# A change to a kernel

A Trainium2 kernel in Tile for eight cores. Each change is traced through the code before it is run; then its result is given, and at the end why.

## The inputs

From the reference program:

~~~python
D_MODEL = 1024
BATCH = 1
SEQ = 256
DEPTH = 1
MOBA_HEAD_DIM = 64
MOBA_HEADS = (D_MODEL // 2) // MOBA_HEAD_DIM
MOBA_WIDTH = MOBA_HEADS * MOBA_HEAD_DIM
MOBA_BLOCK = 256
MOBA_TOPK = 3
Q_BLOCK = 128
GLA_HEADS = 4
GLA_VAL_DIM = (D_MODEL // 2) // GLA_HEADS
GLA_KEY_DIM = GLA_VAL_DIM // 2
GLA_VWIDTH = GLA_HEADS * GLA_VAL_DIM
GLA_KWIDTH = GLA_HEADS * GLA_KEY_DIM
GLA_GATE_RANK = 16
GLA_GATE_TAU = 16.0
GLA_CHUNK = 64
MIX_WIDTH = MOBA_WIDTH + GLA_VWIDTH
IN_COLS = 3 * MOBA_WIDTH + 2 * GLA_KWIDTH + 2 * GLA_VWIDTH + GLA_GATE_RANK
D_FF = 256 * ((8 * D_MODEL // 3 + 255) // 256)
CONV_WIDTH = 3
ROPE_THETA = 10000.0
EPS = 1e-6
kernel_name = "hymba_moba_gla_convglu"
_drawn_inputs = setup_float32
def setup_float32(seed: int = 0) -> dict:
    key = jax.random.key(0)
    ks = jax.random.split(key, 16)
    f32 = jnp.float32
    D, L = D_MODEL, DEPTH
    nrm = lambda k, shape, fan: jax.random.normal(k, shape, f32) * (fan ** -0.5)
    return {
        "x": jax.random.normal(ks[0], (BATCH, SEQ, D), f32),
        "attn_norm_g": 1.0 + 0.02 * jax.random.normal(ks[1], (L, D), f32),
        "w_in": nrm(ks[2], (L, D, IN_COLS), D),
        "w_gate_up": nrm(ks[3], (L, GLA_GATE_RANK, GLA_KWIDTH), GLA_GATE_RANK),
        "b_gate": 0.1 * jax.random.normal(ks[4], (L, GLA_KWIDTH), f32),
        "gla_norm_g": 1.0 + 0.02 * jax.random.normal(ks[5], (L, GLA_HEADS, GLA_VAL_DIM), f32),
        "w_out": nrm(ks[6], (L, MIX_WIDTH, D), MIX_WIDTH),
        "ffn_norm_g": 1.0 + 0.02 * jax.random.normal(ks[7], (L, D), f32),
        "w_ffn_up": nrm(ks[8], (L, D, 2 * D_FF), D),
        "conv_w": nrm(ks[9], (L, CONV_WIDTH, 2 * D_FF), CONV_WIDTH),
        "conv_b": 0.02 * jax.random.normal(ks[10], (L, 2 * D_FF), f32),
        "w_ffn_down": nrm(ks[11], (L, D_FF, D), D_FF),
        "final_norm_g": 1.0 + 0.02 * jax.random.normal(ks[12], (D,), f32),
    }
def setup_float32(seed=0):
    import zlib
    import numpy as np
    out = dict(_drawn_inputs(seed))
    spreads = {}
    factors = {'attn_norm_g': 2.83,
     'b_gate': 3.184,
     'gla_norm_g': 6.462,
     'ffn_norm_g': 4.105,
     'conv_b': 4.192,
     'final_norm_g': 2.892}
    for name, (base, spread) in spreads.items():
        noise = np.random.default_rng([zlib.crc32(name.encode()), seed]).standard_normal(out[name].shape)
        drawn = base * np.exp(spread * noise) if base else spread * noise
        out[name] = __import__('jax').numpy.asarray(drawn.astype(out[name].dtype))
    for name, factor in factors.items():
        out[name] = (out[name] * factor).astype(out[name].dtype)
    return out
def setup_inputs():
    return {k: jnp.asarray(v).astype(jnp.bfloat16) for k, v in setup_float32(0).items()}
~~~

## The kernel

This version passes the check below. Lines that stand in the diff are not repeated here, as marked.

~~~python
import numpy as np
import ml_dtypes
import concourse.bass as bass
from concourse import mybir
BF = mybir.dt.bfloat16
F32 = mybir.dt.float32
AF = mybir.ActivationFunctionType
OP = mybir.AluOpType
AX = mybir.AxisListType
RG = [list(range(8))]
S = 256
EPS = 1e-6
FT = [(0, 128), (128, 128), (256, 96)]
def input_shard_spec():
# ... lines 15 to 53 stand in the diff
    with tc.sbuf_pool(name="sb", bufs=1) as P, tc.psum_pool(name="ps", bufs=1) as Q:
        def sb(shape, dt, name):
# ... lines 56 to 231 stand in the diff
        sm = sb([128, 2], F32, "sm")
        pr = sb([128, 384], BF, "pr")
        for i, (a, b) in enumerate(((0, 128), (128, 384))):
            ve.tensor_reduce(mx[:, i:i + 1], sc[:, a:b], AX.X, OP.max)
            ve.tensor_scalar(mx[:, i:i + 1], mx[:, i:i + 1], -0.125, None, OP.mult)
# ... lines 237 to 254 stand in the diff
                j = c if c < 4 else c - 2
                b = 2 * j + r
# ... lines 257 to 285 stand in the diff
        ac.activation(orr[H], om[H, 1, :], AF.Ln, bias=eps[H])
        ac.activation(orr[H], orr[H], AF.Exp, scale=-0.5)
        ve.tensor_tensor(yT[H], og[H], orr[H], OP.mult)
        Y = sb([128, 8, 256], BF, "Y")
        with tc.collective(replica_groups=RG, shared_outs=[Y[:]], sems=1) as cc:
# ... lines 291 to 408 stand in the diff
~~~

## The check

Each version is built for the chip and then run in the instruction-level simulator with its race detector on. The run must end, and the outputs must be finite and agree with the reference within bounds. A version can fail by a data race, a semaphore race, a deadlock, NaN or inf, wrong values, a read of memory that it has not written, or a refusal by the build. The simulator fills memory that was never written with NaN and refuses most reads of bytes that still belong to an earlier tile. Tile gives a tile its slot at its first write; tiles of one tag take their slots in the order in which the code first writes them, while other ready work may be reordered; a deadlock over slots is found when the kernel is built. The race detector takes semaphore waits and drains, with what follows from them, as order. Queue order serves between TensorE's matmuls and transposes, except in the row-tile case below; on another engine it does not order a compute instruction's write after an earlier compute instruction's read, whatever the distance. It also counts as data races, when nothing orders them, two engines on one PSUM bank and 32-partition quadrant, reads included; two matmuls from different row tiles of one tiling mode into one bank and quadrant; and two Pool instructions in which different Q7 cores both read or both write the same 16 partitions, the cores being counted from each operand's start partition. A wait on an engine's compute instruction covers its earlier compute instructions. Most reads of SBUF or PSUM bytes last written under another tensor's name are refused, padding included.

## Change 1, to the kernel above

~~~diff
--- before.py
+++ after.py
@@ -15,39 +15,28 @@
     ax = ("core_a", "core_b", "hbm")
     return {"w_out": (None, None, ax), "w_ffn_down": (None, ax, None)}
 def _consts():
+    bf = ml_dtypes.bfloat16
     p = np.arange(128)[:, None]
     n = np.arange(128)[None, :]
     ident = (p == n).astype(np.float32)
-    mneg = np.where(n <= p, 0.0, -1e30).astype(np.float32)
     dup = (p % 64 == n % 64).astype(np.float32)
-    def gm(par, base, blocks):
-        cols = []
-        for j in blocks:
-            t = 32 * (2 * j + par) + np.arange(32)[None, :]
-            cols.append(np.where(base + p <= t, 0.125, 0.0))
-        return np.concatenate(cols, 1)
-    me = np.concatenate([gm(0, 0, range(4)), gm(0, 128, (2, 3))], 1)
-    mo = np.concatenate([gm(1, 0, range(4)), gm(1, 128, (2, 3))], 1)
-    m = np.arange(32)[None, :]
-    sel0 = ((p % 16 == m % 16) & (m < 16)).astype(np.float32)
-    sel1 = ((p % 16 == m % 16) & (m >= 16)).astype(np.float32)
-    avg = np.full((128, 128), 1.0 / 128, np.float32)
     pos = np.arange(S, dtype=np.float64)[None, :]
     d = np.arange(128)[:, None] % 64
     inv = 1.0 / (10000.0 ** ((d % 32) / 32.0))
     ang = pos * inv
     cs = np.where(p < 64, np.cos(ang), np.where(d < 32, -np.sin(ang), np.sin(ang)))
-    big = np.concatenate([mneg, dup, me, mo, sel0, sel1, avg, cs], 1)
-    blk = np.where(p % 32 == n % 32, 1.0 / 1024, 0.0).astype(np.float32)
-    bf = ml_dtypes.bfloat16
-    return ident.astype(bf), big.astype(bf), blk
+    sel = [(4 * (p % 16) + q == np.arange(64)[None, :]).astype(np.float32) for q in range(4)]
+    k = np.arange(64)
+    blk = np.where(k[:, None] // 4 == k[None, :] // 4, 1.0 / 1024, 0.0).astype(np.float32)
+    return (ident.astype(bf), np.concatenate([dup, cs], 1).astype(bf),
+            np.concatenate(sel, 1).astype(bf), blk)
 def kernel(tc, ins, outs):
     nc = tc.nc
-    ident_np, big_np, blk_np = _consts()
+    ident_np, dcs_np, sel_np, blk_np = _consts()
     ident_d = nc.inline_tensor(ident_np, name="c_ident")
-    big_d = nc.inline_tensor(big_np, name="c_big")
+    dcs_d = nc.inline_tensor(dcs_np, name="c_dcs")
+    sel_d = nc.inline_tensor(sel_np, name="c_sel")
     blk_d = nc.inline_tensor(blk_np, name="c_blk")
-    NB = big_np.shape[1]
     pe, ve, ac, gp, sy = nc.tensor, nc.vector, nc.scalar, nc.gpsimd, nc.sync
     w_in = ins["w_in"][0].rearrange("(k p) c -> p k c", p=128)
     x_d = ins["x"][0]
@@ -56,176 +45,199 @@
             return P.tile(shape, dt, name=name)
         def ps(shape, dt, name, bank):
             return Q.tile(shape, dt, name=name, tag=f"b{bank}")
-        ac.preload_act_table_set("natural_log_exp_and_others")
-        xin = [sb([128, 1024], BF, f"x{i}") for i in range(2)]
-        ident = sb([128, 128], BF, "ident")
-        prm = sb([64, 128], BF, "prm")
-        big = sb([128, NB], BF, "big")
-        for i in range(2):
-            sy.dma_start(out=xin[i][:], in_=x_d[i * 128:(i + 1) * 128, :])
-        ac.dma_start(out=ident[:], in_=ident_d[:])
-        ve.memset(prm[:], 0.0)
-        ac.dma_start(out=prm[0:8, :], in_=ins["attn_norm_g"][0].rearrange("(k p) -> k p", p=128))
         pid = sy.partition_id()
-        wA = sb([128, 8, 128], BF, "wA")
-        gp.memset(wA[:], 0.0)
-        wB = sb([128, 8, 2, 128], BF, "wB")
-        wD = sb([128, 8, 2, 128], BF, "wD")
-        wC = sb([128, 8, 3, 64], BF, "wC")
         o64 = pid * 64
         hh = pid // 2
         oth = (hh * 4 + 1 - pid) * 64
+        xin = [sb([128, 1024], BF, f"x{i}") for i in range(2)]
+        ident = sb([128, 128], BF, "ident")
+        prm = sb([8, 128], BF, "prm")
+        dcs = sb([128, 384], BF, "dcs")
+        wA = sb([128, 8, 128], BF, "wA")
+        for i in range(2):
+            ac.dma_start(out=xin[i][:], in_=x_d[i * 128:(i + 1) * 128, :])
+        ac.dma_start(out=ident[:], in_=ident_d[:])
+        ac.dma_start(out=prm[:], in_=ins["attn_norm_g"][0].rearrange("(k p) -> k p", p=128))
+        ac.preload_act_table_set("natural_log_exp_and_others")
+        ve.memset(wA[:, :, 16:64], 0.0)
+        wB = sb([128, 8, 2, 64], BF, "wB")
+        wD = sb([128, 8, 2, 128], BF, "wD")
+        wC = sb([128, 8, 3, 64], BF, "wC")
+        gup = sb([17, 64], BF, "gup")
         sy.dma_start(out=wA[:, :, 0:16], in_=w_in[:, :, 3072:3088])
         sy.dma_start(out=wA[:, :, 64:128], in_=w_in[:, :, bass.ds(o64 + 2560, 64)])
-        sy.dma_start(out=wB[:, :, 0, 0:64], in_=w_in[:, :, bass.ds(hh * 64 + 1536, 64)])
-        sy.dma_start(out=wB[:, :, 1, 0:64], in_=w_in[:, :, bass.ds(hh * 64 + 1792, 64)])
-        gup = sb([17, 128], BF, "gup")
-        wgu = ins["w_gate_up"][0]
-        bg = ins["b_gate"]
-        sy.dma_start(out=gup[0:16, 0:64], in_=wgu[:, bass.ds(hh * 64, 64)])
-        sy.dma_start(out=gup[16:17, 0:64], in_=bg[:, bass.ds(hh * 64, 64)])
-        sy.dma_start(out=gup[0:16, 64:128], in_=wgu[:, bass.ds(hh * 64, 64)])
-        sy.dma_start(out=gup[16:17, 64:128], in_=bg[:, bass.ds(hh * 64, 64)])
-        sy.dma_start(out=big[:], in_=big_d[:])
+        sy.dma_start(out=gup[0:16, :], in_=ins["w_gate_up"][0][:, bass.ds(hh * 64, 64)])
+        sy.dma_start(out=gup[16:17, :], in_=ins["b_gate"][:, bass.ds(hh * 64, 64)])
+        sy.dma_start(out=wD[:, :, 1, 0:64], in_=w_in[:, :, bass.ds(o64 + 512, 64)])
         sy.dma_start(out=wD[:, :, 0, 0:64], in_=w_in[:, :, bass.ds(o64, 64)])
-        sy.dma_start(out=wD[:, :, 1, 0:64], in_=w_in[:, :, bass.ds(o64 + 512, 64)])
+        sy.dma_start(out=wB[:, :, 0, :], in_=w_in[:, :, bass.ds(hh * 64 + 1536, 64)])
+        sy.dma_start(out=wB[:, :, 1, :], in_=w_in[:, :, bass.ds(hh * 64 + 1792, 64)])
+        sy.dma_start(out=dcs[:], in_=dcs_d[:])
         sy.dma_start(out=wC[:, :, 0, :], in_=w_in[:, :, bass.ds(o64 + 1024, 64)])
         sy.dma_start(out=wC[:, :, 1, :], in_=w_in[:, :, bass.ds(oth + 2048, 64)])
         sy.dma_start(out=wC[:, :, 2, :], in_=w_in[:, :, bass.ds(o64 + 2048, 64)])
-        sy.dma_start(out=prm[8:16, :], in_=ins["ffn_norm_g"][0].rearrange("(k p) -> k p", p=128))
-        ggn = ins["gla_norm_g"].rearrange("o h d -> o (h d)")
-        sy.dma_start(out=prm[16:17, 64:128], in_=ggn[:, bass.ds(o64, 64)])
-        cwf = ins["conv_w"][0]
-        cbf = ins["conv_b"]
-        for h in range(2):
-            for t, (c0, cn) in enumerate(FT):
-                ct = h * 3 + t
-                r = 20 + ct * 4
-                off = pid * 352 + (h * 2816 + c0)
-                sy.dma_start(out=prm[r:r + 3, 0:cn], in_=cwf[:, bass.ds(off, cn)])
-                sy.dma_start(out=prm[r + 3:r + 4, 0:cn], in_=cbf[:, bass.ds(off, cn)])
+        gcol = sb([128, 2], BF, "gcol")
+        ggn = ins["gla_norm_g"].rearrange("o h d -> (h d) o")
+        sy.dma_start(out=gcol[64:128, 0:1], in_=ggn[bass.ds(o64, 64), :])
         xsl = sb([128, 2, 128], BF, "xsl")
         sy.dma_start(out=xsl[:], in_=x_d.rearrange("(i p) d -> p i d", p=128)[:, :, bass.ds(pid * 128, 128)])
         wO = sb([128, 8, 128], BF, "wO")
         wo_d = ins["w_out"][0].rearrange("(s r q) d -> s q r d", s=2, q=64)
         for s in range(2):
             sy.dma_start(out=wO[s * 64:(s + 1) * 64], in_=wo_d[s])
+        sy.dma_start(out=gcol[:, 1:2], in_=ins["ffn_norm_g"].rearrange("o d -> d o")[bass.ds(pid * 128, 128), :])
+        cvr = sb([8, 352], BF, "cvr")
+        sy.dma_start(out=cvr[0:6, :], in_=ins["conv_w"][0].rearrange("j (h c) -> (j h) c", h=2)[:, bass.ds(pid * 352, 352)])
+        sy.dma_start(out=cvr[6:8, :], in_=ins["conv_b"].rearrange("o (h c) -> (o h) c", h=2)[:, bass.ds(pid * 352, 352)])
         wU = sb([128, 8, 2, 352], BF, "wU")
         wu_d = ins["w_ffn_up"][0].rearrange("(k p) (h c) -> p k h c", p=128, h=2)
-        for h in range(2):
-            sy.dma_start(out=wU[:, :, h, :], in_=wu_d[:, :, h, bass.ds(pid * 352, 352)])
+        for k in range(0, 8, 4):
+            for h in range(2):
+                sy.dma_start(out=wU[:, k:k + 4, h, :], in_=wu_d[:, k:k + 4, h, bass.ds(pid * 352, 352)])
         wF = sb([128, 3, 1024], BF, "wF")
         wf_d = ins["w_ffn_down"][0]
-        for t, (c0, cn) in enumerate(FT):
-            sy.dma_start(out=wF[0:cn, t, :], in_=wf_d[c0:c0 + cn, :])
-        blk = sb([128, 128], F32, "blk")
-        sy.dma_start(out=blk[:], in_=blk_d[:])
-        fg = sb([128, 256], BF, "fg")
-        for q in range(4):
-            sy.dma_start(out=fg[32 * q:32 * q + 32, :],
-                         in_=ins["final_norm_g"][q * 256:(q + 1) * 256].partition_broadcast(32))
-        c = 0
-        def bigc(n):
-            nonlocal c
-            c += n
-            return big[:, c - n:c]
-        mneg, dup, mE, mO, sel0, sel1, avg, cs = [bigc(n) for n in (128, 128, 192, 192, 32, 32, 128, 256)]
+        sel = sb([128, 256], BF, "sel")
+        blk = sb([64, 64], F32, "blk")
+        fg = sb([64, 256], BF, "fg")
+        dup, cs = dcs[:, 0:128], dcs[:, 128:384]
+        wrm = sb([128, 512], BF, "wrm")
+        ve.memset(wrm[:], 0.0)
         eps = sb([128, 1], F32, "eps")
         ve.memset(eps[:], EPS)
-        ones = sb([128, 128], BF, "ones")
-        ve.memset(ones[:], 1.0 / 1024)
+        one = sb([128, 128], BF, "one")
+        ve.memset(one[:], 1.0)
+        avg = sb([128, 128], BF, "avg")
+        ve.memset(avg[:], 1.0 / 128)
+        inv1k = sb([128, 1], BF, "inv1k")
+        ve.memset(inv1k[:], 1.0 / 1024)
+        lr = sb([17, 256], BF, "lr")
+        ve.memset(lr[:], 1.0)
+        U = sb([128, 128], BF, "U")
+        gp.affine_select(U[:], one[:], [[1, 128]], OP.is_ge, 0.0, base=0, channel_multiplier=-1)
+        Bm = sb([128, 128], BF, "Bm")
+        gp.affine_select(Bm[:], one[:], [[32, 4], [0, 32]], OP.is_ge, 0.0, base=15, channel_multiplier=-1)
+        Dm = sb([128, 128], BF, "Dm")
+        gp.tensor_tensor(Dm[:], U[:], Bm[:], OP.subtract)
+        c18 = sb([128, 192], BF, "c18")
+        ve.memset(c18[:], 0.125)
+        msk = sb([128, 2, 192], BF, "msk")
+        for r in range(2):
+            gp.affine_select(msk[:, r, 0:128], c18[:, 0:128], [[64, 4], [1, 32]], OP.is_ge, 0.0, base=32 * r,
+                             channel_multiplier=-1)
+            gp.affine_select(msk[:, r, 128:192], c18[:, 0:64], [[64, 2], [1, 32]], OP.is_ge, 0.0, base=32 * r,
+                             channel_multiplier=-1)
+        mneg = sb([128, 128], BF, "mneg")
+        gp.affine_select(mneg[:], wrm[:, 0:128], [[-1, 128]], OP.is_ge, -1e30, base=0, channel_multiplier=1)
         kh = sb([128, 4, 256], BF, "kh")
         gp.memset(kh[:], 0.0)
-        ss = sb([128, 2], F32, "ss")
-        junk = [sb([128, 1024], BF, f"junk{i}") for i in range(2)]
-        ac.activation(junk[0][:], xin[0][:], AF.Square, accum_out=ss[:, 0:1])
-        ve.scalar_tensor_tensor(junk[1][:], xin[1][:], 1.0, xin[1][:], OP.mult, OP.mult, accum_out=ss[:, 1:2])
-        rs = sb([128, 2], F32, "rs")
-        xs = [sb([128, 1024], BF, f"xs{i}") for i in range(2)]
-        xT = sb([128, 8, 256], BF, "xT")
-        prT = sb([128, 64], F32, "prT")
-        pp = ps([128, 64], BF, "pp", 6)
-        for i in range(2):
-            ac.activation(rs[:, i:i + 1], ss[:, i:i + 1], AF.Ln, bias=eps[:], scale=1.0 / 1024)
-            ac.activation(rs[:, i:i + 1], rs[:, i:i + 1], AF.Exp, scale=-0.5)
-            ve.tensor_scalar(xs[i][:], xin[i][:], rs[:, i:i + 1], None, OP.mult)
+        hs = [sb([128, 2, 258], BF, f"hs{t}") for t in range(3)]
+        for t in range(3):
+            gp.memset(hs[t][:, :, 0:2], 0.0)
+        xz = [sb([128, 8, 16, 4], BF, f"xz{a}") for a in range(2)]
+        for a in range(2):
+            gp.memset(xz[a][:], 0.0)
+        def warm(n, bank):
+            w = ps([128, 512], F32, f"wm{nc.next_id()}", bank)
+            for _ in range(n):
+                pe.matmul(w[:], lhsT=wrm[:, 0:128], rhs=wrm[:], start=True, stop=True)
+        warm(5, 5)
         gat = sb([128, 8], F32, "gat")
         pg = ps([128, 8], BF, "pg", 7)
         pe.transpose(pg[:], prm[0:8, :], ident[0:8, 0:8])
         ve.tensor_copy(gat[:], pg[:])
+        ss = sb([128, 2], F32, "ss")
+        rs = sb([128, 2], F32, "rs")
+        junk = sb([128, 1024], BF, "junk")
+        xT = sb([128, 8, 256], BF, "xT")
         pxT = [ps([128, 4, 256], BF, f"pxT{b}", b) for b in range(2)]
         for i in range(2):
             for k in range(8):
-                pe.transpose(pxT[k // 4][:, k % 4, i * 128:(i + 1) * 128], xs[i][:, k * 128:(k + 1) * 128], ident[:])
+                pe.transpose(pxT[k // 4][:, k % 4, i * 128:(i + 1) * 128], xin[i][:, k * 128:(k + 1) * 128], ident[:])
+        for i in range(2):
+            ac.activation(junk[:], xin[i][:], AF.Square, accum_out=ss[:, i:i + 1])
         for k in range(8):
-            if k % 2 == 0:
+            if k in (0, 1, 2, 3, 4, 6):
                 ve.tensor_scalar(xT[:, k, :], pxT[k // 4][:, k % 4, :], gat[:, k:k + 1], None, OP.mult)
             else:
                 ac.activation(xT[:, k, :], pxT[k // 4][:, k % 4, :], AF.Copy, scale=gat[:, k:k + 1])
-        lz = ps([128, 2, 256], F32, "lz", 2)
+        ac.activation(rs[:], ss[:], AF.Ln, bias=eps[:], scale=1.0 / 1024)
+        ac.activation(rs[:], rs[:], AF.Exp, scale=-0.5)
+        rdg = sb([128, 2, 128], BF, "rdg")
+        R_p = ps([128, 256], F32, "R_p", 7)
+        for i in range(2):
+            ve.tensor_scalar(rdg[:, i, :], ident[:], rs[:, i:i + 1], None, OP.mult)
+            pe.matmul(R_p[:, i * 128:(i + 1) * 128], lhsT=one[:], rhs=rdg[:, i, :], start=True, stop=True)
+        R = sb([128, 256], F32, "R")
+        ac.copy(R[:], R_p[:])
+        lz = ps([128, 256], F32, "lz", 2)
         for k in range(8):
-            pe.matmul(lz[:, 0, :], lhsT=wA[:, k, :], rhs=xT[:, k, :], start=(k == 0), stop=(k == 7))
-        lr = sb([17, 256], BF, "lr")
-        ve.memset(lr[:], 1.0)
-        ve.tensor_copy(lr[0:16, :], lz[0:16, 0, :])
-        pe.matmul(lz[:, 1, :], lhsT=gup[:], rhs=lr[:], start=True, stop=True)
-        for s in range(2):
-            gp.tensor_copy(wB[:, :, s, 64:128], wB[:, :, s, 0:64])
+            pe.matmul(lz[:], lhsT=wA[:, k, :], rhs=xT[:, k, :], start=(k == 0), stop=(k == 7))
+        ve.tensor_tensor(lr[0:16, :], lz[0:16, :], R[0:16, :], OP.mult)
+        zn = ps([128, 2, 64], F32, "zn", 7)
+        for i in range(2):
+            pe.matmul(zn[:, i, :], lhsT=lr[:, i * 128:(i + 1) * 128], rhs=gup[:], start=True, stop=True)
+        za = sb([128, 2, 64], F32, "za")
+        ac.activation(za[:], zn[:], AF.Abs)
+        ac.activation(za[:], za[:], AF.Exp, scale=-1.0)
+        ac.activation(za[:], za[:], AF.Ln, bias=1.0)
+        ls = sb([128, 2, 2, 64], BF, "ls")
+        for i in range(2):
+            ve.scalar_tensor_tensor(ls[:, i], zn[:, i].unsqueeze(1).to_broadcast([128, 2, 64]), 0.0,
+                                    za[:, i].unsqueeze(1).to_broadcast([128, 2, 64]), OP.min, OP.subtract)
+        G = ps([128, 2, 256], F32, "G", 1)
+        l0, l1 = [ls[:, i].rearrange("p c d -> p (c d)") for i in range(2)]
+        pe.matmul(G[:, 0, 0:128], lhsT=l0, rhs=U[:], start=True, stop=True)
+        pe.matmul(G[:, 0, 128:256], lhsT=l0, rhs=one[:], start=True, stop=False)
+        pe.matmul(G[:, 0, 128:256], lhsT=l1, rhs=U[:], start=False, stop=True)
+        pe.matmul(G[:, 1, 0:128], lhsT=l0, rhs=Dm[:], start=True, stop=True)
+        pe.matmul(G[:, 1, 128:256], lhsT=l1, rhs=Dm[:], start=True, stop=True)
+        rf = sb([128, 4], F32, "rf")
+        G4 = G[:, 0].rearrange("p (j r t) -> p j r t", j=4, r=2)
+        ve.tensor_scalar(rf[0:64, :], G4[0:64, :, 0, 15], 1.0 / 16, None, OP.mult)
+        ve.tensor_scalar(rf[64:128, :], G4[64:128, :, 1, 15], 1.0 / 16, None, OP.mult)
+        kx = sb([128, 4, 256], BF, "kx")
+        for j in range(4):
+            n = 64 * (j + 1)
+            ac.activation(kx[:, j, 0:n], G[:, 0, 0:n], AF.Exp, bias=rf[:, j:j + 1], scale=-1.0 / 16)
+        qx = sb([128, 256], BF, "qx")
+        ac.activation(qx[:], G[:, 1], AF.Exp, scale=1.0 / 16)
+        for s in (1, 0):
             gp.tensor_copy(wD[:, :, s, 64:96], wD[:, :, s, 32:64])
             gp.tensor_copy(wD[:, :, s, 96:128], wD[:, :, s, 0:32])
-        gqk = ps([128, 2, 256], F32, "gqk", 3)
+        qk = ps([128, 2, 256], F32, "qk", 4)
+        for s in (1, 0):
+            for k in range(8):
+                pe.matmul(qk[:, s, :], lhsT=wD[:, k, s, :], rhs=xT[:, k, :], start=(k == 0), stop=(k == 7))
+        cR = sb([128, 256], F32, "cR")
+        ve.tensor_tensor(cR[:], cs, R[:], OP.mult)
+        q2 = sb([128, 256], BF, "q2")
+        k2 = sb([128, 256], BF, "k2")
+        ve.tensor_tensor(k2[:], qk[:, 1, :], cR[:], OP.mult)
+        ve.tensor_tensor(q2[:], qk[:, 0, :], cR[:], OP.mult)
+        gqk = ps([128, 256], F32, "gqk", 3)
+        for k in range(8):
+            pe.matmul(gqk[:], lhsT=wB[:, k].rearrange("p s c -> p (s c)"), rhs=xT[:, k, :], start=(k == 0), stop=(k == 7))
+        gqs = sb([128, 256], BF, "gqs")
+        ve.tensor_tensor(gqs[:], gqk[:], R[:], OP.mult)
+        gd = ps([128, 2, 256], F32, "gd", 6)
         for s in range(2):
-            for k in range(8):
-                pe.matmul(gqk[:, s, :], lhsT=wB[:, k, s, :], rhs=xT[:, k, :], start=(k == 0), stop=(k == 7))
-        za = sb([128, 256], F32, "za")
-        ac.activation(za[:], lz[:, 1, :], AF.Abs)
-        ac.activation(za[:], za[:], AF.Exp, scale=-1.0)
-        ac.activation(za[:], za[:], AF.Ln, bias=1.0)
-        ls = sb([128, 256], F32, "ls")
-        ve.scalar_tensor_tensor(ls[:], lz[:, 1, :], 0.0, za[:], OP.min, OP.subtract)
-        G = sb([128, 256], F32, "G")
-        ve.tensor_tensor_scan(G[:], ls[:], ls[:], 0.0, OP.add, OP.bypass)
-        G4 = G[:].rearrange("p (j r t) -> p j r t", j=4, r=2)
-        rf = sb([128, 4], F32, "rf")
-        ac.activation(rf[0:64, :], G4[0:64, :, 0, 15], AF.Copy, scale=1.0 / 16)
-        ac.activation(rf[64:128, :], G4[64:128, :, 1, 15], AF.Copy, scale=1.0 / 16)
-        kx = sb([128, 4, 256], BF, "kx")
+            H = slice(64 * s, 64 * s + 64)
+            pe.matmul(gd[:, s, :], lhsT=dup[H, :], rhs=gqs[H, :], start=True, stop=True)
         kT = sb([128, 256], BF, "kT")
-        ve.tensor_copy(kT[:], gqk[:, 1, :])
+        ac.copy(kT[:], gd[:, 1, :])
         for j in range(4):
             n = 64 * (j + 1)
-            ac.activation(kx[:, j, 0:n], G[:, 0:n], AF.Exp, bias=rf[:, j:j + 1], scale=-1.0 / 16)
             ve.tensor_tensor(kh[:, j, 0:n], kx[:, j, 0:n], kT[:, 0:n], OP.mult)
-        qd = sb([128, 8, 32], F32, "qd")
-        G8 = G[:].rearrange("p (b t) -> p b t", t=32)
-        ve.tensor_tensor(qd[:], G8, G8[:, :, 15:16].to_broadcast([128, 8, 32]), OP.subtract)
-        qx = sb([128, 256], BF, "qx")
-        ac.activation(qx[:], qd[:].rearrange("p b t -> p (b t)"), AF.Exp, scale=1.0 / 16)
         qh = sb([128, 256], BF, "qh")
-        ve.tensor_tensor(qh[:], gqk[:, 0, :], qx[:], OP.mult)
-        qk = ps([128, 2, 256], F32, "qk", 4)
-        for s in range(2):
-            for k in range(8):
-                pe.matmul(qk[:, s, :], lhsT=wD[:, k, s, :], rhs=xT[:, k, :], start=(k == 0), stop=(k == 7))
-        q2 = sb([128, 256], BF, "q2")
-        k2 = sb([128, 256], BF, "k2")
-        ve.tensor_tensor(k2[:], qk[:, 1, :], cs, OP.mult)
-        ve.tensor_tensor(q2[:], qk[:, 0, :], cs, OP.mult)
-        kd = ps([128, 256], F32, "kd", 1)
+        ve.tensor_tensor(qh[:], gd[:, 0, :], qx[:], OP.mult)
+        kd = ps([128, 256], F32, "kd", 3)
         pe.matmul(kd[:], lhsT=dup, rhs=k2[:], start=True, stop=True)
         kr = sb([128, 256], BF, "kr")
         ac.copy(kr[:], kd[:])
-        vn_p = ps([128, 2, 192], F32, "vn_p", 5)
-        for i in range(2):
-            for k in range(8):
-                pe.matmul(vn_p[:, i, :], lhsT=xT[:, k, i * 128:(i + 1) * 128],
-                          rhs=wC[:, k].rearrange("p s c -> p (s c)"), start=(k == 0), stop=(k == 7))
-        vn = sb([128, 2, 192], BF, "vn")
-        ve.tensor_copy(vn[:], vn_p[:])
         sc = ps([128, 384], F32, "sc", 0)
-        pe.matmul(sc[:, 0:128], lhsT=ident[:], rhs=mneg, start=True, stop=False)
+        pe.matmul(sc[:, 0:128], lhsT=ident[:], rhs=mneg[:], start=True, stop=False)
         pe.matmul(sc[:, 0:128], lhsT=q2[:, 0:128], rhs=kr[:, 0:128], start=False, stop=True)
-        pe.matmul(sc[:, 256:384], lhsT=ident[:], rhs=mneg, start=True, stop=False)
+        pe.matmul(sc[:, 256:384], lhsT=ident[:], rhs=mneg[:], start=True, stop=False)
         pe.matmul(sc[:, 256:384], lhsT=q2[:, 128:256], rhs=kr[:, 128:256], start=False, stop=True)
         pe.matmul(sc[:, 128:256], lhsT=q2[:, 128:256], rhs=kr[:, 0:128], start=True, stop=True)
         mx = sb([128, 2], F32, "mx")
@@ -237,18 +249,29 @@
             ac.activation(pr[:, a:b], sc[:, a:b], AF.Exp, bias=mx[:, i:i + 1], scale=0.125, accum_out=sm[:, i:i + 1])
             ve.reciprocal(sm[:, i:i + 1], sm[:, i:i + 1])
             ve.tensor_scalar(pr[:, a:b], pr[:, a:b], sm[:, i:i + 1], None, OP.mult)
+        vn_p = ps([128, 2, 192], F32, "vn_p", 5)
+        vn = sb([128, 2, 192], BF, "vn")
+        for a, b in ((0, 1), (1, 3)):
+            for i in range(2):
+                for k in range(8):
+                    pe.matmul(vn_p[:, i, a * 64:b * 64], lhsT=xT[:, k, i * 128:(i + 1) * 128],
+                              rhs=wC[:, k, a:b].rearrange("p s c -> p (s c)"), start=(k == 0), stop=(k == 7))
+                if i == 0:
+                    ve.tensor_scalar(vn[:, i, a * 64:b * 64], vn_p[:, i, a * 64:b * 64], rs[:, i:i + 1], None, OP.mult)
+                else:
+                    ac.activation(vn[:, i, a * 64:b * 64], vn_p[:, i, a * 64:b * 64], AF.Copy, scale=rs[:, i:i + 1])
         pt_p = ps([128, 384], BF, "pt_p", 4)
-        for b, dst in ((0, 0), (1, 1), (2, 2)):
-            pe.transpose(pt_p[:, dst * 128:(dst + 1) * 128], pr[:, b * 128:(b + 1) * 128], ident[:])
+        for b in range(3):
+            pe.transpose(pt_p[:, b * 128:(b + 1) * 128], pr[:, b * 128:(b + 1) * 128], ident[:])
         pt = sb([128, 384], BF, "pt")
         ve.tensor_copy(pt[:], pt_p[:])
         yT = sb([128, 256], BF, "yT")
-        yo = ps([64, 256], F32, "yo", 5)
+        yo = ps([64, 256], F32, "yo", 7)
         pe.matmul(yo[:, 0:128], lhsT=vn[:, 0, 0:64], rhs=pt[:, 0:128], start=True, stop=True)
         pe.matmul(yo[:, 128:256], lhsT=vn[:, 0, 0:64], rhs=pt[:, 128:256], start=True, stop=False)
         pe.matmul(yo[:, 128:256], lhsT=vn[:, 1, 0:64], rhs=pt[:, 256:384], start=False, stop=True)
         ac.copy(yT[0:64, :], yo[:])
-        pA = [ps([128, 192], F32, f"pA{r}", 6 + r) for r in range(2)]
+        pA = [ps([128, 192], F32, f"pA{r}", (2, 6)[r]) for r in range(2)]
         for r in range(2):
             lo = slice(64 * r, 64 * r + 64)
             for c in range(6):
@@ -257,29 +280,31 @@
                 pe.matmul(pA[r][:, c * 32:(c + 1) * 32], lhsT=kh[lo, j, 128 * (c // 4):128 * (c // 4) + 128],
                           rhs=qh[lo, b * 32:(b + 1) * 32], start=True, stop=True)
         AT = sb([128, 6, 2, 32], BF, "AT")
-        for r, m in ((0, mE), (1, mO)):
+        for r in range(2):
             ve.tensor_tensor(AT[:, :, r, :], pA[r][:].rearrange("p (j t) -> p j t", t=32),
-                             m.rearrange("p (j t) -> p j t", t=32), OP.mult)
+                             msk[:, r].rearrange("p (j t) -> p j t", t=32), OP.mult)
         ATf = AT[:].rearrange("p j r t -> p (j r t)")
-        om = ps([128, 2, 256], F32, "om", 3)
+        om = ps([128, 2, 256], F32, "om", 1)
         pe.matmul(om[:, 0, 0:128], lhsT=vn[:, 0, 64:192], rhs=ATf[:, 0:128], start=True, stop=True)
         pe.matmul(om[:, 0, 128:256], lhsT=vn[:, 0, 64:192], rhs=ATf[:, 128:256], start=True, stop=False)
         pe.matmul(om[:, 0, 128:256], lhsT=vn[:, 1, 64:192], rhs=ATf[:, 256:384], start=False, stop=True)
         osq = sb([128, 256], BF, "osq")
         ac.activation(osq[:], om[:, 0, :], AF.Square)
-        pe.matmul(om[:, 1, :], lhsT=avg, rhs=osq[:], start=True, stop=True)
-        pe.transpose(pp[:], prm[:], ident[0:64, 0:64])
-        ve.tensor_copy(prT[:], pp[:])
+        pe.matmul(om[:, 1, :], lhsT=avg[:], rhs=osq[:], start=True, stop=True)
+        gcf = sb([128, 2], F32, "gcf")
+        ve.tensor_copy(gcf[64:128, 0:1], gcol[64:128, 0:1])
         H = slice(64, 128)
+        zr = sb([128, 256], F32, "zr")
         ra = sb([128, 256], F32, "ra")
         rm = sb([128, 256], F32, "rm")
         gs = sb([128, 256], F32, "gs")
-        ac.activation(ra[H], lz[H, 0, :], AF.Abs)
+        ve.tensor_tensor(zr[H], lz[H, :], R[H, :], OP.mult)
+        ac.activation(ra[H], zr[H], AF.Abs)
         ac.activation(ra[H], ra[H], AF.Exp, scale=-1.0)
         ac.activation(ra[H], ra[H], AF.Ln, bias=1.0)
-        ve.scalar_tensor_tensor(rm[H], lz[H, 0, :], 0.0, ra[H], OP.min, OP.subtract)
+        ve.scalar_tensor_tensor(rm[H], zr[H], 0.0, ra[H], OP.min, OP.subtract)
         ac.activation(rm[H], rm[H], AF.Exp)
-        ve.scalar_tensor_tensor(gs[H], lz[H, 0, :], prT[H, 16:17], rm[H], OP.mult, OP.mult)
+        ve.scalar_tensor_tensor(gs[H], zr[H], gcf[H, 0:1], rm[H], OP.mult, OP.mult)
         og = sb([128, 256], F32, "og")
         ve.tensor_tensor(og[H], om[H, 0, :], gs[H], OP.mult)
         orr = sb([128, 256], F32, "orr")
@@ -291,118 +316,151 @@
             (sem,) = cc.sems
             n = cc.remote_dma_broadcast_einops(Y[:], yT[:], remote_sem=sem, repeat="R p f -> S p R f")
             cc.wait_inc(sem, n, acquire=[Y[:]])
-        x1p = ps([128, 256], F32, "x1p", 6)
+        ve.tensor_copy(gcf[:, 1:2], gcol[:, 1:2])
+        for t, (c0, cn) in enumerate(FT):
+            sy.dma_start(out=wF[0:cn, t, :], in_=wf_d[c0:c0 + cn, :])
+        sy.dma_start(out=sel[:], in_=sel_d[:])
+        sy.dma_start(out=blk[:], in_=blk_d[:])
+        sy.dma_start(out=fg[:], in_=ins["final_norm_g"].rearrange("(q j) -> q j", q=4).partition_broadcast(16))
+        x1p = ps([128, 256], F32, "x1p", 5)
         for i in range(2):
             pe.matmul(x1p[:, i * 128:(i + 1) * 128], lhsT=xsl[:, i, :], rhs=ident[:], start=(i == 0), stop=False)
         for r in range(8):
             pe.matmul(x1p[:], lhsT=wO[:, r, :], rhs=Y[:, r, :], start=False, stop=(r == 7))
+        x1g = sb([128, 256], BF, "x1g")
+        for i in range(2):
+            ve.tensor_scalar(x1g[:, i * 128:(i + 1) * 128], x1p[:, i * 128:(i + 1) * 128], gcf[:, 1:2], None, OP.mult)
+        sqs = sb([128, 256], BF, "sqs")
+        ac.activation(sqs[:], x1p[:], AF.Square)
         x1o = sb([128, 256], BF, "x1o")
-        ve.tensor_copy(x1o[:], x1p[:])
+        ac.copy(x1o[:], x1p[:])
+        ssp = ps([128, 2], F32, "ssp", 7)
+        for i in range(2):
+            pe.matmul(ssp[:, i:i + 1], lhsT=sqs[:, i * 128:(i + 1) * 128], rhs=inv1k[:], start=True, stop=True)
+        sso = sb([128, 2], F32, "sso")
+        ve.tensor_copy(sso[:], ssp[:])
         X1 = sb([128, 8, 256], BF, "X1")
-        with tc.collective(replica_groups=RG, shared_outs=[X1[:]], sems=1) as cc:
-            (sem,) = cc.sems
-            n = cc.remote_dma_broadcast_einops(X1[:], x1o[:], remote_sem=sem, repeat="R p f -> S p R f")
-            cc.wait_inc(sem, n, acquire=[X1[:]])
-        for k in range(8):
-            ve.tensor_scalar(wU[:, k], wU[:, k], prT[:, 8 + k:9 + k], None, OP.mult)
-        dg = sb([128, 6, 3, 128], BF, "dg")
-        for ct in range(6):
+        SS = sb([128, 8, 2], F32, "SS")
+        xr = sb([128, 8, 32], BF, "xr")
+        with tc.collective(replica_groups=RG, shared_outs=[X1[:], SS[:], xr[:]], sems=4) as cc:
+            for i in range(2):
+                hh_ = slice(i * 128, (i + 1) * 128)
+                n = cc.remote_dma_broadcast_einops(X1[:, :, hh_], x1g[:, hh_], remote_sem=cc.sems[i], repeat="R p f -> S p R f")
+                cc.wait_inc(cc.sems[i], n, acquire=[X1[:, :, hh_]])
+            n = cc.remote_dma_broadcast_einops(SS[:], sso[:], remote_sem=cc.sems[2], repeat="R p f -> S p R f")
+            cc.wait_inc(cc.sems[2], n, acquire=[SS[:]])
+            n = cc.remote_dma_broadcast_einops(xr[:], x1o[:], remote_sem=cc.sems[3], rearrange="R d (S t) -> S d R t", sizes=dict(t=32))
+            cc.wait_inc(cc.sems[3], n, acquire=[xr[:]])
+        cvT = sb([128, 3, 8], F32, "cvT")
+        cvp = ps([128, 3, 8], BF, "cvp", 6)
+        for t, (c0, cn) in enumerate(FT):
+            pe.transpose(cvp[0:cn, t, :], cvr[:, c0:c0 + cn], ident[0:8, 0:8])
+            ve.tensor_copy(cvT[0:cn, t, :], cvp[0:cn, t, :])
+        def cv(t, j, h):
+            cn = FT[t][1]
+            return cvT[0:cn, t, j * 2 + h:j * 2 + h + 1]
+        dg = sb([96, 2, 3, 96], BF, "dg")
+        for h in range(2):
             for j in range(3):
-                gp.tensor_scalar(dg[:, ct, j, :], ident[:], prT[:, 20 + ct * 4 + j:21 + ct * 4 + j], None, OP.mult)
-        hs = [sb([128, 258], BF, f"hs{ct}") for ct in range(6)]
-        for ct in range(6):
-            gp.memset(hs[ct][:, 0:2], 0.0)
-        sq = sb([128, 8, 256], BF, "sq")
-        msp = ps([128, 256], F32, "msp", 7)
-        for k in range(8):
-            if k % 4 == 3:
-                ac.activation(sq[:, k, :], X1[:, k, :], AF.Square)
-            else:
-                ve.tensor_tensor(sq[:, k, :], X1[:, k, :], X1[:, k, :], OP.mult)
+                ve.tensor_scalar(dg[:, h, j, :], ident[0:96, 0:96], cv(2, j, h), None, OP.mult)
         hT = [sb([128, 256], BF, f"hT{t}") for t in range(3)]
-        hps = []
-        def up(t):
+        hps = [ps([128, 2, 256], F32, f"hp{t}", t) for t in range(3)]
+        def up(t, lo, n):
             c0, cn = FT[t]
-            hp = ps([128, 2, 256], F32, f"hp{t}", t)
             for h in range(2):
                 for k in range(8):
-                    pe.matmul(hp[0:cn, h, :], lhsT=wU[:, k, h, c0:c0 + cn], rhs=X1[:, k, :], start=(k == 0), stop=(k == 7))
-            hps.append(hp)
+                    pe.matmul(hps[t][0:cn, h, lo:lo + n], lhsT=wU[:, k, h, c0:c0 + cn], rhs=X1[:, k, lo:lo + n],
+                              start=(k == 0), stop=(k == 7))
+        up(0, 0, 128)
+        up(0, 128, 128)
+        tot = sb([128, 2], F32, "tot")
+        ve.tensor_reduce(tot[:], SS[:].rearrange("p r i -> p i r"), AX.X, OP.add)
+        ac.activation(tot[:], tot[:], AF.Ln, bias=eps[:])
+        ac.activation(tot[:], tot[:], AF.Exp, scale=-0.5)
+        rd2 = sb([128, 2, 128], BF, "rd2")
+        rbp = ps([128, 256], F32, "rbp", 7)
+        for i in range(2):
+            ve.tensor_scalar(rd2[:, i, :], ident[:], tot[:, i:i + 1], None, OP.mult)
+            pe.matmul(rbp[:, i * 128:(i + 1) * 128], lhsT=one[:], rhs=rd2[:, i, :], start=True, stop=True)
         rb = sb([128, 256], F32, "rb")
-        def tail(t):
-            c0, cn = FT[t]
-            hc = ps([128, 2, 256], F32, f"hc{t}", 3 + t)
+        ac.copy(rb[:], rbp[:])
+        ac.preload_act_table_set("silu_and_others")
+        up(1, 0, 256)
+        up(2, 0, 256)
+        def scale(t):
+            cn = FT[t][1]
+            ve.tensor_tensor(hs[t][0:cn, :, 2:258], hps[t][0:cn], rb[0:cn].unsqueeze(1).to_broadcast([cn, 2, 256]), OP.mult)
+        def gate(t, g, v, vbias):
+            cn = FT[t][1]
+            gt = sb([128, 256], BF, f"gt{t}")
+            ac.activation(gt[0:cn, :], g, AF.Silu, bias=cv(t, 3, 0) if vbias else 0.0)
+            v4, g4 = [y.rearrange("p (s a t) -> p s a t", a=2, t=16) for y in (v, gt[0:cn, :])]
+            for a in range(2):
+                o = hT[t][0:cn, a * 128:(a + 1) * 128].rearrange("p (s t) -> p s t", t=16)
+                if vbias:
+                    ve.scalar_tensor_tensor(o, v4[:, :, a, :], cv(t, 3, 1), g4[:, :, a, :], OP.add, OP.mult)
+                else:
+                    ve.tensor_tensor(o, v4[:, :, a, :], g4[:, :, a, :], OP.mult)
+        def conv_ve(t):
+            cn = FT[t][1]
+            c = sb([128, 2, 256], BF, f"cv{t}")
             for h in range(2):
-                ct = h * 3 + t
-                ve.tensor_tensor(hs[ct][0:cn, 2:258], hps[t][0:cn, h, :], rb[0:cn, :], OP.mult)
-                for j in range(3):
-                    pe.matmul(hc[0:cn, h, :], lhsT=dg[0:cn, ct, j, 0:cn], rhs=hs[ct][0:cn, j:j + 256],
-                              start=(j == 0), stop=(j == 2))
-            gt = sb([128, 256], F32, f"gt{t}")
-            ac.activation(gt[0:cn, :], hc[0:cn, 0, :], AF.Silu, bias=prT[0:cn, 20 + t * 4 + 3:21 + t * 4 + 3])
-            vb = 20 + (3 + t) * 4 + 3
-            ve.scalar_tensor_tensor(hT[t][0:cn, :], hc[0:cn, 1, :], prT[0:cn, vb:vb + 1], gt[0:cn, :], OP.add, OP.mult)
-        up(0)
-        for k in range(8):
-            pe.matmul(msp[:], lhsT=ones[:], rhs=sq[:, k, :], start=(k == 0), stop=(k == 7))
-        ac.activation(rb[:], msp[:], AF.Ln, bias=eps[:])
-        ac.activation(rb[:], rb[:], AF.Exp, scale=-0.5)
-        up(1)
-        tail(0)
-        up(2)
-        tail(1)
-        tail(2)
-        D = []
+                ac.activation(c[0:cn, h, :], hs[t][0:cn, h, 2:258], AF.Identity, bias=cv(t, 3, h), scale=cv(t, 2, h))
+                for j in (1, 0):
+                    ve.scalar_tensor_tensor(c[0:cn, h, :], hs[t][0:cn, h, j:j + 256], cv(t, j, h), c[0:cn, h, :], OP.mult, OP.add)
+            gate(t, c[0:cn, 0, :], c[0:cn, 1, :], False)
+        scale(0)
+        conv_ve(0)
+        scale(1)
+        scale(2)
+        conv_ve(1)
+        hc = ps([128, 2, 256], F32, "hc", 7)
         for h in range(2):
-            ds_ = sb([128, 2, 512], BF, f"dsend{h}")
+            for j in range(3):
+                pe.matmul(hc[0:96, h, :], lhsT=dg[:, h, j, :], rhs=hs[2][0:96, h, j:j + 256], start=(j == 0), stop=(j == 2))
+        gate(2, hc[0:96, 0, :], hc[0:96, 1, :], True)
+        ac.preload_act_table_set("natural_log_exp_and_others")
+        dps = [[ps([128, 512], F32, f"dp{a}{h}", ((3, 4), (5, 6))[a][h]) for h in range(2)] for a in range(2)]
+        def down(t, a):
+            cn = FT[t][1]
+            lw = hT[t][0:cn, a * 128:(a + 1) * 128]
+            for h in range(2):
+                pe.matmul(dps[a][h][:], lhsT=lw, rhs=wF[0:cn, t, h * 512:(h + 1) * 512], start=(t == 0), stop=(t == 2))
+        for t in range(3):
             for a in range(2):
-                dp = ps([128, 512], F32, f"dp{h}{a}", (0, 1, 2, 6)[h * 2 + a])
-                for t, (c0, cn) in enumerate(FT):
-                    pe.matmul(dp[:], lhsT=hT[t][0:cn, a * 128:(a + 1) * 128], rhs=wF[0:cn, t, h * 512:(h + 1) * 512],
-                              start=(t == 0), stop=(t == 2))
-                if a == 0:
-                    ve.tensor_copy(ds_[:, a, :], dp[:])
-                else:
-                    ac.copy(ds_[:, a, :], dp[:])
-            dr = sb([128, 2, 512], BF, f"drecv{h}")
+                down(t, a)
+        od = outs[0][0].rearrange("(s a t) (q j) -> a (t q) s j", s=8, a=2, q=4)
+        for a in range(2):
+            for q in range(4):
+                gp.tensor_copy(xz[a][:, 2 * q:2 * q + 2, :, q], xr[:, 2 * q:2 * q + 2, 16 * a:16 * a + 16])
+        for a in range(2):
+            ds_ = sb([128, 1024], BF, f"dsend{a}")
+            ve.tensor_copy(ds_[:, 0:512], dps[a][0][:])
+            ac.copy(ds_[:, 512:1024], dps[a][1][:])
+            dr = sb([128, 1024], BF, f"drecv{a}")
             with tc.collective(replica_groups=RG, shared_outs=[dr[:]], sems=1) as cc:
                 (sem,) = cc.sems
-                n = cc.remote_dma_broadcast_einops(dr[:], ds_[:], remote_sem=sem,
-                                                   rearrange="R (S t) a d -> S (R t) a d", sizes=dict(t=16))
+                n = cc.remote_dma_broadcast_einops(dr[:], ds_[:], remote_sem=sem, rearrange="R (S t) d -> S (R t) d", sizes=dict(t=16))
                 cc.wait_inc(sem, n, acquire=[dr[:]])
-            D.append(dr)
-        pv = ve.partition_id()
-        xt = sb([128, 8, 2, 16], BF, "xt")
-        X1v = X1[:].rearrange("p r (a n) -> p r a n", a=2)
-        ve.tensor_copy(xt[:], X1v[:, :, :, bass.ds(pv * 16, 16)])
-        fin = ps([128, 256], F32, "fin", 7)
-        for r in range(8):
-            q = r // 2
-            pe.matmul(fin[32 * q:32 * q + 32, (r % 2) * 128:(r % 2) * 128 + 128],
-                      lhsT=xt[:, r].rearrange("p a t -> p (a t)"), rhs=ident[:], start=(r % 2 == 0), stop=False,
-                      tile_position=(0, 32 * q))
-        for q in range(4):
-            for a, sl in ((0, sel0), (1, sel1)):
-                pe.matmul(fin[32 * q:32 * q + 32, :], lhsT=sl, rhs=D[q // 2][:, a, (q % 2) * 256:(q % 2) * 256 + 256],
-                          start=False, stop=(a == 1), tile_position=(0, 32 * q))
-        fj = sb([128, 256], BF, "fj")
-        fs = sb([128, 1], F32, "fs")
-        ac.activation(fj[:], fin[:], AF.Square, accum_out=fs[:])
-        ft = ps([128, 1], F32, "ft", 5)
-        pe.matmul(ft[:], lhsT=blk[:], rhs=fs[:], start=True, stop=True)
-        fr = sb([128, 1], F32, "fr")
-        ac.activation(fr[:], ft[:], AF.Ln, bias=eps[:])
-        ac.activation(fr[:], fr[:], AF.Exp, scale=-0.5)
-        fo = sb([128, 256], BF, "fo")
-        ve.scalar_tensor_tensor(fo[:], fin[:], fr[:], fg[:], OP.mult, OP.mult)
-        FG = sb([128, 8, 256], BF, "FG")
-        with tc.collective(replica_groups=RG, shared_outs=[FG[:]], sems=1) as cc:
-            (sem,) = cc.sems
-            n = cc.remote_dma_broadcast_einops(FG[:], fo[:], remote_sem=sem, repeat="R p f -> S p R f")
-            cc.wait_inc(sem, n, acquire=[FG[:]])
-        od = outs[0][0].rearrange("(a s t) (q j) -> q a t s j", a=2, s=8, q=4)
-        for q in range(4):
-            for a in range(2):
-                eng = sy if a == 0 else ac
-                b0 = 32 * q + 16 * a
-                eng.dma_start(out=od[q, a], in_=FG[b0:b0 + 16])
+            fin = ps([64, 256], F32, f"fin{a}", a)
+            for r in range(8):
+                pe.matmul(fin[:, (r % 2) * 128:(r % 2) * 128 + 128], lhsT=xz[a][:, r].rearrange("p t q -> p (t q)"), rhs=ident[:],
+                          start=(r == 0), stop=False)
+            for q in range(4):
+                pe.matmul(fin[:], lhsT=sel[:, q * 64:(q + 1) * 64], rhs=dr[:, q * 256:(q + 1) * 256], start=False, stop=(q == 3))
+            fj = sb([64, 256], BF, f"fj{a}")
+            fs = sb([64, 1], F32, f"fs{a}")
+            ac.activation(fj[:], fin[:], AF.Square, accum_out=fs[:])
+            ft = ps([64, 1], F32, f"ft{a}", 2)
+            pe.matmul(ft[:], lhsT=blk[:], rhs=fs[:], start=True, stop=True)
+            fr = sb([64, 1], F32, f"fr{a}")
+            ac.activation(fr[:], ft[:], AF.Ln, bias=eps[0:64])
+            ac.activation(fr[:], fr[:], AF.Exp, scale=-0.5)
+            fo = sb([64, 256], BF, f"fo{a}")
+            ve.scalar_tensor_tensor(fo[:], fin[:], fr[:], fg[:], OP.mult, OP.mult)
+            FG = sb([64, 8, 256], BF, f"FG{a}")
+            with tc.collective(replica_groups=RG, shared_outs=[FG[:]], sems=1) as cc:
+                (sem,) = cc.sems
+                n = cc.remote_dma_broadcast_einops(FG[:], fo[:], remote_sem=sem, repeat="R p f -> S p R f")
+                cc.wait_inc(sem, n, acquire=[FG[:]])
+            sy.dma_start(out=od[a], in_=FG[:])
~~~

### Trace

1. The hunks, in order.
 - Constants: `big` splits into `dcs` [128,384] and `sel` [128,256]; `blk` becomes [64,64] fp32; masks move on chip.
 - Loads: `prm` shrinks to [8,128]; `wB` and `gup` lose their duplicated halves; `gcol`, `cvr`, `fg` [64,256] are new.
 - Setup: `gp.affine_select` makes `U`, `Bm`, `msk`, `mneg`; `hs`, `xz` and warm matmuls (tag b5) are added.
 - Norm: rows are transposed raw, and `R` [128,256] is made under tag b7.
 - GLA and MoBA: `zn` b7, `G` b1, `qk` b4, `gqk` b3, `gd` b6, `kd` b3, `vn_p` b5, `yo` b7, `pA` b2 and b6, `om` b1.
 - FFN: four semaphores in one collective; `SS`, `xr`, `cvp` b6, `rbp` b7, `hc` b7, `dps` b3 to b6.
 - Tail: two halves `a`, with `fin` b0/b1, `ft` b2 and `FG{a}`.

2. Do the on-chip masks match? `U` keeps 1 where n − p ≥ 0, a prefix sum. `Bm` has 32b + 15 − p ≥ 0, so `Dm` is the prefix minus the block reference at position 15. `msk`, r = 1, j = 2 (c = 4) has 64·0 + t + 32 − p, and key 128 + p against token 128 + 32 + t gives the same. `mneg` keeps the zero of `wrm` where p ≥ n. `msk` and `mneg` agree with the removed arrays.

3. Who writes the new operands? `ve.memset(wA[:, :, 16:64], 0.0)` and the loads of 0:16 and 64:128 cover `wA`. `lr` row 16 keeps the memset 1.0, which multiplies the bias row `gup[16:17]`. `gcol[0:64,0]` is never written, but only `gcol[64:128, 0:1]` and column 1 are read. `cvr` rows are j·2+h for j 0..2, then 6 and 7 for the bias; `cv` indexes `j * 2 + h`. No unwritten byte is read here.

4. Does the late read of `lz` lock tag b2? Tag b2 is written in the order lz, pA0, hp2, ft0, ft1. `zr[H] = lz[H, :] * R[H, :]` stands after the pA matmuls, while pA0 needs lz released. `zr` depends only on `lz` and `R`, and its own tile is new, so it is ready work that may go ahead of the blocked `AT` product. The cycle does not form. The other tags run forward: b7 is pg, R_p, zn, yo, ssp, rbp, hc, each last read before the next is needed.

5. The gate sum: l0 and l1 are [128 tokens, 128]. `G[:, 0, 128:256]` opens with l0·one and closes with l1·U, with no other start between. `ls` takes one PSUM input (`zn`) and one SBUF input (`za`), which VectorE allows. bf16 `ls` costs about 0.002 in the exponent after the 1/16. The values hold.

6. The duplication of GLA q and k. The lines are `H = slice(64 * s, 64 * s + 64)` and `pe.matmul(gd[:, s, :], lhsT=dup[H, :], rhs=gqs[H, :], start=True, stop=True)`.
 - Trip s = 0: operands on SBUF partitions 0..63, K = 64, M = 128, output partitions 0..127, bytes 0..1023 of bank 6.
 - Trip s = 1: operands on partitions 64..127, same K and M, output partitions 0..127, bytes 1024..2047 of the same bank.
 `gd` is [128,2,256] fp32, 2048 bytes, exactly one bank. Are these one row tile or two? The Trainium skill's TensorE page takes the row tile from the operands' start partition, so they lie at rows 0 and 64 of one 64-row tiling mode.

7. Does anything order the two? Both need only `gqs` and `dup`; no read of `gd` lies between, and no semaphore is needed for either. Both are TensorE instructions, so Tile leaves them to queue order. The PSUM page says different row tiles may not access one bank at the same time and that software must synchronise them; it measured PSUM_COLLISION or wrong sums for that case. Disjoint columns do not help, since conflict is by bank and quadrant, and all four quadrants are shared. The check's queue-order exception excludes row tiles too. Nothing printed closes this.

8. Do the pA matmuls repeat it? `lo = slice(64 * r, 64 * r + 64)` also uses two row tiles, but r = 0 writes b2 and r = 1 writes b6. Six matmuls of one r share one row tile. Clean. `zn` (K = 17), `cvp` (K = 8) and `ft` (K = 64) all start at row 0; `hc` and the last `down` have K = 96 from row 0. `gd` is the only such pair.

9. FFN exchange: `ssp` gives per-token sums of x1²/1024, and `SS` [128,8,2] reduced over r gives the mean. Each transfer has its own `cc.sems[i]`. `up(0, 0, 128)` and `up(0, 128, 128)` each finish a group before the next start under tag b0. The taps read `hs[t][.., j:j + 256]` with zeros in columns 0 and 1, so j = 2 is the current token.

10. Tail: hT column a·128 + 16s + t holds token 32s + 16a + t. `sel` maps row p to 4(p%16)+q, and `xz` fills slot q only for r = 2q and 2q+1. Output row 4t+q has stride 256, so `(t q)` merges. For `fin`, r = 0 clears the bank's bits, r = 1 overwrites columns 128..255, and later matmuls add. `fg` is loaded from a source that `partition_broadcast(16)` gives over [4,256], against a [64,256] destination: element order agrees at 4t+q, but whether the builder takes differing ranks is not shown.

11. Weighing: arithmetic, slots and initialisation hold. The rank of the `fg` source is an unsettled build risk, not a shown fault. The `gd` pair is two adjacent, unordered writes from row tiles 0 and 64 into bank 6, with no dependency to separate them on any schedule. The race detector is expected to report a PSUM conflict there first.

Verdict before the run: it fails with a data race (chance of passing: 13 in 100).

### Result

The version failed with a data race.

~~~text
concourse.bass_interp.WorkerRaceCondition: Worker process crashed during simulation: 1 (exit code 1), 2 (exit code 1), 3 (exit code 1), 4 (exit code 1), 5 (exit code 1), 6 (exit code 1), 7 (exit code 1), 8 (exit code 1)
Worker 1 raised bass_rust.PsumBankConflict: PSUM bank conflict (core 0): PE WRITE(gd_318) and the earlier PE WRITE(gd_318) both use PSUM bank 7, partitions 0-31, and nothing orders them: the earlier instruction is PE instruction #152 and engine PE is only synchronized with PE instructions through #100. PSUM collision: two Tensor Engine matmuls from different row tiles (stationary operands at SBUF partitions 0 and 64, tiling mode 64x128) write the same PSUM bank quadrant (partitions 0-127 and 0-127) without ordering. The PE array runs different row tiles of one tiling mode concurrently; on trn2 [cut]
Prior Instruction I-319 :  PE Matmult wait:S[DVE_88]>=22 out=[dt.float32@gd_318_set:[[512, 128], [1, 256]]] in=[dt.bfloat16@gqs_316_set:[[256, 64], [1, 256]], dt.bfloat16@dcs_106_set:[[384, 64], [1, 128]]] start_tensor_calc=True stop_tensor_calc=True tile_size=(64, 128) tile_position=(0, 0) ldweights=False  layer=timed_kernel
Current Instruction I-320 :  PE Matmult out=[dt.float32@gd_318_set+256:[[512, 128], [1, 256]]] in=[dt.bfloat16@gqs_316_set+16384:[[256, 64], [1, 256]], dt.bfloat16@dcs_106_set+24576:[[384, 64], [1, 128]]] start_tensor_calc=True stop_tensor_calc=True tile_size=(64, 128) tile_position=(64, 0) ldweights=False  update:S[PE_88]+=2 layer=timed_kernel
Prior Instruction Traceback:
File "kernel.py", line 225, in kernel
pe.matmul(gd[:, s, :], lhsT=dup[H, :], rhs=gqs[H, :], start=True, stop=True)
~~~

## Trying a fix

Steps 6 and 7 found this fault. The message's I-319 and I-320 are the trips s = 0 and s = 1 of the `gd` loop, at `tile_position` (0, 0) and (64, 0). Its bank 7 is the physical bank behind tag b6. Each half needs its own bank.

~~~diff
--- before.py
+++ after.py
@@ -220,15 +220,15 @@
         gqs = sb([128, 256], BF, "gqs")
         ve.tensor_tensor(gqs[:], gqk[:], R[:], OP.mult)
-        gd = ps([128, 2, 256], F32, "gd", 6)
+        gd = [ps([128, 256], F32, f"gd{s}", (6, 5)[s]) for s in range(2)]
         for s in range(2):
             H = slice(64 * s, 64 * s + 64)
-            pe.matmul(gd[:, s, :], lhsT=dup[H, :], rhs=gqs[H, :], start=True, stop=True)
+            pe.matmul(gd[s][:], lhsT=dup[H, :], rhs=gqs[H, :], start=True, stop=True)
         kT = sb([128, 256], BF, "kT")
-        ac.copy(kT[:], gd[:, 1, :])
+        ac.copy(kT[:], gd[1][:])
         for j in range(4):
             n = 64 * (j + 1)
             ve.tensor_tensor(kh[:, j, 0:n], kx[:, j, 0:n], kT[:, 0:n], OP.mult)
         qh = sb([128, 256], BF, "qh")
-        ve.tensor_tensor(qh[:], gd[:, 0, :], qx[:], OP.mult)
+        ve.tensor_tensor(qh[:], gd[0][:], qx[:], OP.mult)
         kd = ps([128, 256], F32, "kd", 3)
         pe.matmul(kd[:], lhsT=dup, rhs=k2[:], start=True, stop=True)
~~~

The two row tiles now write tags b6 and b5. Tag b5 runs wm, gd1, vn_p, x1p, dp10, dp11 excluded; `vn_p` waits only for the `kT` copy, which needs nothing from `vn`, so no slot cycle forms. The PSUM total stays eight banks, and the same values reach `kT` and `qh`. The first run reached simulation, so the `fg` shapes built. What remains is a fault in the exchanges or tail, or bf16 rounding of `rdg` beyond the bounds. Chance of passing: 80 in 100.

The patched version passed the check.

The pass confirms that separate banks remove the conflict; the patched version was not run on a chip. The patch cures the fault and keeps the change. It adds one slot wait: `vn_p` now waits for `gd1` to be read.

One wording is too strong and one is unclear. "Each half needs its own bank": a real order between the writes would also do. "dp10, dp11 excluded": `dp10` is on tag b5, and only `dp11` is not; it is on b6.

## Why change 1 failed

The Trainium skill's PSUM page gives the deciding rule: different row tiles may not access one bank at the same time, and software must order them. Before the change, the doubled columns of `wB` let full-height matmuls write both halves, all from one row tile. The fault is real on a chip: the page measured a collision error at four or more fp32 columns, and each matmul here has 256. This kernel was not run on one.

The trace in hindsight. Steps 6 and 7 decided it, and the cause is right. Four details are false. Steps 6 and 11 place the writes in "bank 6"; 6 is only the tag number, and the message gives physical bank 7. Step 7 says that no semaphore is needed for either matmul, but I-319 waits on `S[DVE_88]`; only between the two writes is there no wait. Step 1 lists `fg` among the new tiles, but the earlier version already had it at [128, 256]. It also counts `hs` among the added tiles, but the earlier version had six `hs` tiles of [128, 258], with the same zeroed columns. Step 5's "about 0.002" is an estimate without working. The patched version keeps the late `lz` read and the `fg` load, so its pass settles steps 4 and 10 for builder and simulator: no slot cycle, and the differing ranks are accepted. Neither was a second fault.

To carry over. When matmuls of one tiling mode take their operands from different row tiles, here SBUF partitions 0 and 64, check that their outputs share no PSUM bank and quadrant, or that a wait or an explicit drain orders them; disjoint columns and TensorE queue order do not separate them. A PSUM tile for each row tile is the simple way.
